# A change to a kernel

A Trainium2 kernel in Tile. Each change is traced through the code before it is run; then its result is given, and at the end why.

## The inputs

From the reference program:

~~~python
D_MODEL = 1024
BATCH = 1
SEQ = 512
DEPTH = 2
N_MEM = 256
EPS = 1e-6
NEG_INF = -1e30
HEAD_DIM = 64
ROPE_DIM = HEAD_DIM // 4
ROPE_THETA = 500000.0
A_HEADS = 8
A_WIDTH = A_HEADS * HEAD_DIM
MOBA_BLOCK = 256
MOBA_TOPK = 3
MOBA_QCHUNK = 32
B_GROUPS = 8
B_WIDTH = B_GROUPS * HEAD_DIM
GMLP_CHUNK = 128
GLA_HEADS = 4
GLA_DK = (D_MODEL // 2) // GLA_HEADS
GLA_DV = D_MODEL // GLA_HEADS
GLA_LOWRANK = 16
GLA_TAU = 16.0
GLA_CHUNK = 64
X_HEADS = 4
X_HEAD_DIM = D_MODEL // X_HEADS
D_FF = -(-8 * D_MODEL // (3 * 256)) * 256
EV_IN = 3 * A_WIDTH + 2 * B_WIDTH
OD_IN = 2 * GLA_HEADS * GLA_DK + 2 * GLA_HEADS * GLA_DV
kernel_name = 'hybrid_moba_gmlp_gla_trunk'
~~~

The reference program's inputs, by name, type and shape:

~~~text
x: float32 [1, 512, 1024]
mem: float32 [1, 256, 1024]
positions: int32 [1, 512]
norm_mix: float32 [2, 1024]
norm_mem_q: float32 [2, 1024]
norm_mem_kv: float32 [2, 1024]
norm_ffn: float32 [2, 1024]
ev_w_in: float32 [1, 1024, 2560]
ev_q_gain: float32 [1, 64]
ev_k_gain: float32 [1, 64]
ev_w_s: float32 [1, 8, 128, 128]
ev_b_s: float32 [1, 8, 128]
ev_ln_g: float32 [1, 8, 64]
ev_ln_b: float32 [1, 8, 64]
ev_w_out: float32 [1, 1024, 1024]
od_w_in: float32 [1, 1024, 3072]
od_w_g1: float32 [1, 1024, 16]
od_w_g2: float32 [1, 16, 512]
od_b_g: float32 [1, 512]
od_o_gain: float32 [1, 4, 256]
od_w_out: float32 [1, 1024, 1024]
xa_w_q: float32 [2, 1024, 1024]
xa_w_kv: float32 [2, 1024, 2048]
xa_q_gain: float32 [2, 256]
xa_k_gain: float32 [2, 256]
xa_w_out: float32 [2, 1024, 1024]
ffn_w_gu: float32 [2, 1024, 5632]
ffn_w_down: float32 [2, 2816, 1024]
~~~

## The kernel

This version passes the check below. Parts that the changes do not touch are left out, as marked.

~~~python
from collections import deque
from contextlib import ExitStack
from decimal import Decimal
import concourse.bass as bass
import concourse.tile as tile
from concourse import mybir
from concourse._compat import with_exitstack
F32 = mybir.dt.float32
F32R = mybir.dt.float32r
BF16 = mybir.dt.bfloat16
I32 = mybir.dt.int32
AF = mybir.ActivationFunctionType
ALU = mybir.AluOpType
AX = mybir.AxisListType
PSUM = bass.MemoryType.PSUM
P = 128
T = 512
NT = T // P
D = 1024
KD = D // P
MEM = 256
FF = 2816
EPS = 1e-6
INV_FREQ = [1.0, 0.1939227432012558, 0.03760603070259094, 0.007292664609849453,
            0.0014142135623842478, 0.00027424818836152554, 5.3182957344688475e-05,
            1.0313385246263351e-05]
TWO_PI_LO = 6.283185
def _inv_two_pi_pieces(n=6, bits=12):
    pi = Decimal("3.14159265358979323846264338327950288419716939937510")
    rest = int((Decimal(1) / (2 * pi)) * (Decimal(2) ** 120))
    out, pos = [], 120
    for _ in range(n):
        top = rest.bit_length()
        sh = max(top - bits, 0)
        hi = rest >> sh
        out.append(float(hi) * 2.0 ** (sh - pos))
        rest -= hi << sh
    return out
class Slots:
    def __init__(self, pool, n):
        self.pool, self.free_list = pool, deque(range(n))
        self.owner, self.count = {}, 0
    def get(self, shape=(P, T), dtype=F32):
        i = self.free_list.popleft()
        self.count += 1
        t = self.pool.tile(list(shape), dtype, tag=f"slot{i}", name=f"slot{i}_{self.count}")
        self.owner[id(t)] = (i, t)
        return t
    def free(self, *ts):
        for t in ts:
            i, _ = self.owner.pop(id(t))
            self.free_list.append(i)
@with_exitstack
def trunk(ctx: ExitStack, tc: tile.TileContext, io, out):
    nc = tc.nc
    V, A, G, PE = nc.vector, nc.scalar, nc.gpsimd, nc.tensor
    cp = ctx.enter_context(tc.tile_pool(name="const", bufs=1))
    wp = ctx.enter_context(tc.tile_pool(name="wts", bufs=3))
    tp = ctx.enter_context(tc.tile_pool(name="tmp", bufs=5))
    sp = ctx.enter_context(tc.tile_pool(name="small", bufs=8))
    pm = ctx.enter_context(tc.tile_pool(name="pmm", bufs=4, space=PSUM))
    pa = ctx.enter_context(tc.tile_pool(name="patt", bufs=2, space=PSUM))
    slp = ctx.enter_context(tc.tile_pool(name="slots", bufs=1))
    sl = Slots(slp, NSLOTS)
    def ps_mm():
        return pm.tile([P, T], F32, tag="mm", name="ps_mm")
    def ps_s():
        return pa.tile([P, T], F32, tag="s", name="ps_s")
    def ps_t():
        return pa.tile([P, T], F32, tag="t", name="ps_t")
    banks = {"m": ps_mm, "s": ps_s, "t": ps_t}
    def tmp(dtype=F32, tag="tmp", bufs=TMP):
        return tp.tile([P, T], dtype, tag=tag, name=tag, bufs=bufs)
    def small(n, dtype=F32, bufs=8):
        return sp.tile([P, n], dtype, tag=f"s{n}", name=f"s{n}", bufs=bufs)
    def split(h, l, src, scale=None):
        if scale is None:
            A.activation(h, src, AF.Copy)
            V.tensor_tensor(l, src, h.bitcast(F32), ALU.subtract)
        else:
            A.activation(h, src, AF.Copy, scale=scale)
            V.scalar_tensor_tensor(l, src, scale, h.bitcast(F32), ALU.mult, ALU.subtract)
    def split_slots(src, scale=None):
        h, l = sl.get(dtype=F32R), sl.get(dtype=F32R)
        split(h, l, src, scale)
        return h, l
    def load_w(ap, shape):
        raw = wp.tile(shape, F32, tag="raw", name="raw", bufs=NRAW)
        nc.sync.dma_start(raw, ap)
        return split_w(raw, shape)
    def split_w(raw, shape):
        h = wp.tile(shape, F32R, tag="wh", name="wh", bufs=NWH)
        l = wp.tile(shape, F32R, tag="wl", name="wl", bufs=NWL)
        split(h, l, raw)
        return h, l
    def mm3(ps, ah, al, bh, bl, start, stop):
        PE.matmul(ps, ah, bh, start=start, stop=False)
        PE.matmul(ps, ah, bl, start=False, stop=False)
        PE.matmul(ps, al, bh, start=False, stop=stop)
    def transpose(ps, src):
        PE.transpose(ps, src, ident)
    def rsqrt_cols(src, n, scale):
        m = small(n)
        V.tensor_scalar(m, src, scale, EPS, ALU.mult, ALU.add)
        r = small(n)
        G.tensor_tensor(r, m, mhalf[:, :n], ALU.pow)
        return r
    ident = cp.tile([P, P], F32, name="ident")
# ... lines 109 to 111 left out
    ones = cp.tile([P, 1], F32, name="ones")
    V.memset(ones, 1.0)
    ones_r = cp.tile([P, P], F32R, name="ones_r")
    V.tensor_scalar(ones_r, ident, 0.0, 1.0, ALU.mult, ALU.add)
    mhalf = cp.tile([P, 16], F32, name="mhalf")
    V.memset(mhalf, -0.5)
    rows_a = cp.tile([16, P], F32, name="rows_a")
    nc.scalar.dma_start(rows_a, io["norm_mix"].rearrange("l (k p) -> (l k) p", p=P))
    x_t = [[sl.get(), sl.get()] for _ in range(NT)]
    first = io["ev_w_in"][0].rearrange("(k p) c -> p k c", p=P)[:, 0:2, 2048:2048 + T]
    first_w = wp.tile([P, 2, T], F32, tag="raw", name="raw", bufs=NRAW)
# ... lines 123 to 127 left out
    rows = cp.tile([P, P], F32, name="rows")
    r0 = {}
    n = 0
    with tc.issue_after(made.ins):
# ... lines 132 to 148 left out
        pos_i = cp.tile([P, NT], I32, name="pos_i")
        nc.gpsimd.dma_start(pos_i, io["positions"].rearrange("b (t p) -> p (b t)", p=P))
        rgain = cp.tile([P, 2, 16], F32, name="rgain")
        nc.gpsimd.dma_start(rgain[:, 0, :], io["ev_q_gain"][0:1, 0:16].to_broadcast([P, 16]))
        params = nc.gpsimd.dma_start(rgain[:, 1, :], io["ev_k_gain"][0:1, 0:16].to_broadcast([P, 16]))
    pca = cp.tile([P, 16], F32, name="pca")
    ps = ps_t()
    PE.transpose(ps[:, :16], rows_a, ident[:16, :16])
    V.tensor_copy(pca, ps[:, :16])
    pc = cp.tile([P, nrow], F32, name="pc")
    def pcol(name, i):
        if name == "norm_mix":
            return pca[:, i:i + 1]
        return pc[:, r0[name] + i:r0[name] + i + 1]
# ... lines 163 to 165 left out
    ss4 = cp.tile([P, NT, 2], F32, name="ss4")
    def squares(hf):
        for t in range(NT):
            j = tmp()
            A.activation(j, x_t[t][hf], AF.Square, accum_out=ss4[:, t, hf:hf + 1])
    squares(0)
    for k in range(KD):
        ps = banks[XP[k]]()
# ... lines 174 to 184 left out
    def rb_of(rcol):
# ... lines 186 to 191 left out
        ps = ps_t()
        PE.matmul(ps, ones_r, dh, start=True, stop=False)
        PE.matmul(ps, ones_r, dl, start=False, stop=True)
        rb = tp.tile([P, T], F32, tag="rb", name="rb", bufs=1)
        A.activation(rb, ps, AF.Copy)
        return rb
    def col_sums(ps, src):
        for t in range(NT):
            PE.matmul(ps[:, t:t + 1], src[:, t * P:(t + 1) * P], ones, start=True, stop=True)
# ... lines 201 to 206 left out
    nm = Norm()
    nm.h, nm.l, nm.rcol, nm.rb = hH, hL, rcol, rb
    def prep(nm, m, gcol):
        h, l = split_slots(xT[m], gcol)
        nm.h.append(h)
        nm.l.append(l)
        sum_squares(nm, m)
    def sum_squares(nm, m):
        if m == 0:
            nm.acc = sl.get()
            A.activation(nm.acc, xT[m], AF.Square)
        else:
            sq = tmp()
            A.activation(sq, xT[m], AF.Square)
            V.tensor_tensor(nm.acc, nm.acc, sq, ALU.add)
    def prep7(nm, m, gcol):
        y = sl.get((P, 2, MEM))
        yf = y.rearrange("p a b -> p (a b)")
        A.activation(yf, xT[m], AF.Copy, scale=gcol)
        nm.y.append(y)
        if len(nm.y) == 2:
            blocks7(nm, *nm.y)
            nm.y = []
    def blocks7(nm, y0, y1):
        first = len(nm.ops) % 2 == 0
        h, l = [[sl.get((P, 2, MEM), F32R) for _ in range(3)] for _ in range(2)]
        split(h[0][:, 0, :], l[0][:, 0, :], y0[:, 0, :])
        e = sl.get((P, 2, MEM))
        V.tensor_tensor(e[:, 0, :], y0[:, 1, :], y1[:, 1, :], ALU.subtract)
        V.tensor_tensor(e[:, 1, :], e[:, 0, :], y0[:, 0, :], ALU.subtract)
        if first:
            nm.e4 = sl.get((P, 2, MEM))
        V.tensor_tensor(nm.e4[:, 0 if first else 1, :], y1[:, 0, :], e[:, 1, :], ALU.add)
        V.tensor_tensor(y0[:, 1, :], y0[:, 0, :], y0[:, 1, :], ALU.subtract)
        split(h[1], l[1], y1)
        split(h[0][:, 1, :], l[0][:, 1, :], y0[:, 1, :])
        split(h[2], l[2], e)
        sl.free(y0, y1, e)
        op = {"A11": (h[0], l[0], 0), "S3": (h[0], l[0], 1), "A12": (h[1], l[1], 0), "A22": (h[1], l[1], 1),
              "S1": (h[2], l[2], 0), "S2": (h[2], l[2], 1)}
        nm.ops.append(op)
        nm.slots += h + l
        if not first:
            h4, l4 = sl.get((P, 2, MEM), F32R), sl.get((P, 2, MEM), F32R)
            split(h4, l4, nm.e4)
            sl.free(nm.e4)
            nm.slots += [h4, l4]
            for i in range(2):
                nm.ops[-2 + i]["S4"] = (h4, l4, i)
    def finish(nm, row=True):
        ps = ps_t()
        col_sums(ps, nm.acc)
        sl.free(nm.acc)
        nm.rcol = rsqrt_cols(ps[:, :NT], NT, 1.0 / D)
        if row:
            nm.rb = rb_of(nm.rcol)
    def new_norm():
        nm = Norm()
        nm.h, nm.l = [], []
        nm.y, nm.ops, nm.slots = [], [], []
        return nm
    def free_norm(nm):
        sl.free(*nm.h)
        sl.free(*nm.l)
    def wview(w):
        return w.rearrange("(k p) c -> p k c", p=P)
    def ws_tile(wv, c0, bh, bl, k0=0):
        nk = len(bh)
        wh, wl = load_w(wv[:, k0:k0 + nk, c0:c0 + P], [P, nk, P])
        ps = ps_mm()
        for k in range(nk):
            mm3(ps, wh[:, k, :], wl[:, k, :], bh[k], bl[k], k == 0, k == nk - 1)
        return ps
    def gemm_as(load, ah, al, ntok, evac):
        nk = len(ah)
        pss = [ps_mm() for _ in range(ntok)]
        for kc in range(nk // 2):
            wh, wl = load(kc)
            for t in range(ntok):
                for kk in range(2):
                    k = kc * 2 + kk
                    st, sp_ = k == 0, k == nk - 1
                    a, b = ah[k][:, t * P:(t + 1) * P], al[k][:, t * P:(t + 1) * P]
                    PE.matmul(pss[t], a, wh[:, kk, :], start=st, stop=False)
                    PE.matmul(pss[t], b, wh[:, kk, :], start=False, stop=False)
                    PE.matmul(pss[t], a, wl[:, kk, :], start=False, stop=sp_)
                if kc == nk // 2 - 1:
                    evac(t, pss[t])
    def as_loader(wv, c0, k0=0):
        def load(kc):
            return load_w(wv[:, k0 + 2 * kc:k0 + 2 * kc + 2, c0:c0 + T], [P, 2, T])
        return load
    def mm7(wv, c0, c1, w, ops, sink, tick):
        n2 = len(ops) // 2
        def block(kh, c, p):
            return wv[:, 4 * p + kh:4 * p + kh + 3:2, c:c + w]
        def load(kh, c, p):
            raw = wp.tile([P, 2, T], F32, tag="raw", name="raw", bufs=NRAW)
            nc.sync.dma_start(raw[:, :, 0:w], block(kh, c, p))
            return raw
        def new_hl():
            return (wp.tile([P, 2, T], F32R, tag="wh", name="wh", bufs=NWH),
                    wp.tile([P, 2, T], F32R, tag="wl", name="wl", bufs=NWL))
        q = []
        for p in range(n2):
            q.append([sl.get(), sl.get()])
            for i in range(2):
                k = 4 * p + 2 * i
                nc.sync.dma_start(q[p][i][:, 0:w], wv[:, k, c1:c1 + w])
                nc.gpsimd.dma_start(q[p][i][:, 0:w], wv[:, k, c0:c0 + w], accum_op=ALU.add)
        pa_, pc_, pb_ = [[banks[g]() for _ in range(2)] for g in "mst"]
        def raw_block(kh, c):
            def get(p):
                raw = load(kh, c, p)
                h, l = new_hl()
                split(h[:, :, 0:w], l[:, :, 0:w], raw[:, :, 0:w])
                return h, l
            return get
        def chain_sum(kh=None, c=None):
            def get(p):
                h, l = new_hl()
                for i in range(2):
                    split(h[:, i, 0:w], l[:, i, 0:w], q[p][i][:, 0:w])
                    if kh is not None:
                        nc.gpsimd.dma_start(q[p][i][:, 0:w], wv[:, 4 * p + kh + 2 * i, c:c + w],
                                            accum_op=ALU.add)
                if kh is None:
                    sl.free(*q[p])
                return h, l
            return get
        b12 = []
        for p in range(n2):
            b12.append(wp.tile([P, 2, T], F32, tag="b12", name="b12", bufs=2))
            nc.sync.dma_start(b12[p][:, :, 0:w], block(0, c1, p))
            nc.gpsimd.dma_start(b12[p][:, :, 0:w], block(1, c1, p), accum_op=ALU.add)
        def t3(p):
            h, l = new_hl()
            split(h[:, :, 0:w], l[:, :, 0:w], b12[p][:, :, 0:w])
            return h, l
        def product(acc, first, get, name, end):
            for p in range(n2):
                h, l = get(p)
                tick()
                for i in range(2):
                    oh, ol, j = ops[2 * p + i][name]
                    st, sp_ = first and p == 0 and i == 0, p == n2 - 1 and i == 1
                    for t in range(2):
                        o = acc[t][:, 0:w]
                        ah, al = oh[:, j, t * P:(t + 1) * P], ol[:, j, t * P:(t + 1) * P]
                        PE.matmul(o, ah, h[:, i, 0:w], start=st, stop=False, skip_group_check=True)
                        PE.matmul(o, al, h[:, i, 0:w], start=False, stop=False, skip_group_check=True)
                        PE.matmul(o, ah, l[:, i, 0:w], start=False, stop=sp_, skip_group_check=True)
                        if sp_:
                            sink(end, t, o)
        product(pa_, True, raw_block(0, c0), "A11", "m")
        product(pb_, True, raw_block(1, c0), "A12", "b")
        product(pc_, True, chain_sum(1, c1), "S1", "q")
        product(pc_, False, raw_block(1, c1), "S4", "c")
        product(pa_, False, chain_sum(1, c0), "S2", "u")
        product(pa_, False, t3, "S3", "v")
        product(pa_, False, chain_sum(), "A22", "a")
    def mem_prep(l):
        mh, ml, rss = [], [], []
        ss = [small(2), small(2)]
        for hf in range(2):
            r = [sl.get(), sl.get()]
            for mt in range(2):
                nc.sync.dma_start(r[mt], io["mem"][0, mt * P:(mt + 1) * P, hf * T:(hf + 1) * T])
            for mt in range(2):
                j = sl.get()
                A.activation(j, r[mt], AF.Square, accum_out=ss[mt][:, hf:hf + 1])
                sl.free(j)
            for k2 in range(2):
                ps = ps_s()
                for kk in range(2):
                    k = 2 * k2 + kk
                    for mt in range(2):
                        transpose(ps[:, kk * MEM + mt * P:kk * MEM + (mt + 1) * P],
                                  r[mt][:, k * P:(k + 1) * P])
                h, l_ = sl.get((P, 2, MEM), F32R), sl.get((P, 2, MEM), F32R)
                for kk in range(2):
                    split(h[:, kk, :], l_[:, kk, :], ps[:, kk * MEM:(kk + 1) * MEM],
                          pcol("norm_mem_kv", l * KD + 4 * hf + 2 * k2 + kk))
                mh.append(h)
                ml.append(l_)
            sl.free(*r)
        for mt in range(2):
            s1 = small(1)
            V.tensor_tensor(s1, ss[mt][:, 0:1], ss[mt][:, 1:2], ALU.add)
            rs = cp.tile([P, 1], F32, name=f"rs{l}{mt}")
            V.tensor_copy(rs, rsqrt_cols(s1, 1, 1.0 / D))
            r2 = cp.tile([P, 1], F32, name=f"rs2{l}{mt}")
            V.scalar_tensor_tensor(r2, rs, 1.0 / 256, rs, ALU.mult, ALU.mult)
            rss.append((rs, r2))
        return mh, ml, rss
    def kv_proj(l, mh, ml, rss):
        wv = wview(io["xa_w_kv"][l])
        ah = [mh[k // 2][:, k % 2, :] for k in range(KD)]
        al = [ml[k // 2][:, k % 2, :] for k in range(KD)]
        kh, kl = [], []
        vh = [[None, None], [None, None]]
        vl = [[None, None], [None, None]]
        def keys(half):
            kn = [None, None]
            def evac_k(mt, ps):
# ... lines 412 to 420 left out
                for hh in range(2):
                    V.tensor_scalar(kn[mt][:, hh * MEM:(hh + 1) * MEM], ps[:, hh * MEM:(hh + 1) * MEM],
                                    r[:, hh:hh + 1], None, ALU.mult)
            gemm_as(as_loader(wv, half * T), ah, al, 2, evac_k)
            return kn
        def turn(kn):
            for hh in range(2):
                ps = banks[KV_TURN[l]]()
                for dt in range(2):
                    for mt in range(2):
                        transpose(ps[:, dt * MEM + mt * P:dt * MEM + (mt + 1) * P],
                                  kn[mt][:, hh * MEM + dt * P:hh * MEM + (dt + 1) * P])
                h, l_ = sl.get((P, 2, MEM), F32R), sl.get((P, 2, MEM), F32R)
                for dt in range(2):
                    split(h[:, dt, :], l_[:, dt, :], ps[:, dt * MEM:(dt + 1) * MEM], gkq[l][:, dt:dt + 1])
                kh.append(h)
                kl.append(l_)
            sl.free(*kn)
        def values(half):
            def evac_v(mt, ps):
                vh[mt][half], vl[mt][half] = split_slots(ps, rss[mt][0])
            gemm_as(as_loader(wv, D + half * T), ah, al, 2, evac_v)
        kn = []
        for stage in ("K0", "K1", "T0", "V0", "T1", "V1"):
# ... lines 445 to 455 left out
    def drain(g):
        for last in g:
            pass
        return last
    def out_part(w, k0, ch, cl, done=None):
        for m2 in range(KD // 2):
            out_tiles(wview(w), k0, ch, cl, m2, done)
    def out_tiles(wv, k0, ch, cl, m2, done):
        nk = len(ch)
        wh, wl = load_w(wv[:, k0:k0 + nk, m2 * 2 * P:(m2 + 1) * 2 * P], [P, nk, 2 * P])
        for mm in range(2):
            m = 2 * m2 + mm
            ms = slice(mm * P, (mm + 1) * P)
            ps = ps_mm()
            for k in range(nk):
                mm3(ps, wh[:, k, ms], wl[:, k, ms], ch[k], cl[k], k == 0, k == nk - 1)
            V.tensor_tensor(xT[m], ps, xT[m], ALU.add)
            if done is not None:
                done(m)
    def out_last(w, k0, ch, cl, nm, gname, l, seven=False):
        make = prep7 if seven else prep
        out_part(w, k0, ch, cl, lambda m: make(nm, m, pcol(gname, l * KD + m)))
        if not seven:
            finish(nm)
    wv = wview(io["ev_w_in"][0])
    conH, conL = [None] * 8, [None] * 8
    ps = ps_t()
    PE.transpose(ps[:, :nrow], rows[:nrow, :], ident[:nrow, :nrow])
    V.tensor_copy(pc, ps[:, :nrow])
    colq = cp.tile([P, 1], F32, name="colq")
# ... lines 486 to 489 left out
    for l in range(2):
        g = cp.tile([P, 2], F32, name=f"gkq{l}")
# ... lines 492 to 494 left out
    ang = cp.tile([P, 1, NT, 8], F32, name="ang")
    posf = cp.tile([P, NT], F32, name="posf")
# ... lines 497 to 500 left out
    NP_ = len(pieces)
    parts = cp.tile([P, 2, NT * 8], F32R, name="parts")
# ... lines 503 to 505 left out
    NR = 2 * NT * 8
# ... lines 507 to 511 left out
    prodr = sl.get((P, NP_, NR))
    def frac(dst, src, ti, tr):
        V.tensor_copy(ti, src)
        V.tensor_copy(tr, ti)
        V.tensor_tensor(dst, src, tr, ALU.subtract)
    frac(prod, prod, prodi, prodr)
    rev = cp.tile([P, 2, NT * 8], F32, name="rev")
    V.tensor_reduce(rev[:, 0, :], prod.rearrange("p i (a n) -> p n (i a)", a=2), AX.X, ALU.add)
    sl.free(prod, prodi, prodr)
    ri = cp.tile([P, 2 * NT * 8], I32, name="ri")
    rr = cp.tile([P, 2 * NT * 8], F32, name="rr")
# ... lines 523 to 526 left out
    sc = cp.tile([P, 2, NT, 8], F32, name="sc")
    A.activation(sc.rearrange("p a t j -> p a (t j)"), rev, AF.Sin, scale=TWO_PI_LO)
    tab = cp.tile([P, 2, NT, 4, 8], F32, name="tab")
# ... lines 530 to 537 left out
    def qk_group(g):
        view = wv[:, :, 0:1024].rearrange("p k (s c) -> p k s c", s=2)
        qn = [None] * NT
        def load(kc):
            return load_w4(view[:, 2 * kc:2 * kc + 2, :, g * 256:(g + 1) * 256])
        def load_w4(ap):
            raw = wp.tile([P, 2, T], F32, tag="raw", name="raw", bufs=NRAW)
            for kk in range(2):
                nc.sync.dma_start(raw[:, kk, :].rearrange("p (s c) -> p s c", s=2), ap[:, kk])
            return split_w(raw, [P, 2, T])
# ... lines 548 to 562 left out
                def bc(ap, n):
                    return ap.unsqueeze(1).to_broadcast([P, 4, n])
# ... lines 565 to 572 left out
    def qk_turn(qn, new_ps):
        res = []
        for b in range(4):
            ps = new_ps()
            for t in range(NT):
                transpose(ps[:, t * P:(t + 1) * P], qn[t][:, b * P:(b + 1) * P])
            res.append(split_slots(ps, colq if b < 2 else None))
        sl.free(*qn)
        return res
    def moba_pair(j, qk):
        for pr in (j % 2,):
# ... lines 584 to 586 left out
            for par in range(2):
# ... lines 588 to 617 left out
                for gi, grp in enumerate(((0,), (1, 3), (2,))):
# ... lines 619 to 627 left out
                    if gi < 3:
                        hl = wp.tile([P, 2, T], F32R, tag="b12", name="b12", bufs=2)
# ... lines 630 to 652 left out
    maskneg = cp.tile([P, P], BF16, name="maskneg")
    identb = cp.tile([P, P], BF16, name="identb")
    V.tensor_copy(identb, ident)
    mz = sp.tile([P, P], F32, tag="cm", name="mz", bufs=1)
# ... lines 657 to 662 left out
    uT, qn, qk, st = [], {}, {}, {}
    def gating_rows():
        lng, lnb = sl.get(), sl.get()
        with tc.issue_after(params.ins):
            gating_row_loads(lng, lnb)
        st["ln"] = lng, lnb
    def gating_row_loads(lng, lnb):
        nc.gpsimd.dma_start(lng, io["ev_ln_g"].rearrange("l g d -> l (g d)").to_broadcast([P, T]))
        nc.gpsimd.dma_start(lnb, io["ev_ln_b"].rearrange("l g d -> l (g d)").to_broadcast([P, T]))
# ... lines 672 to 716 left out
    def gating_u(m):
        ps = ws_tile(wv, 1536 + m * P, nm.h, nm.l)
        u = sl.get()
        V.tensor_tensor(u, ps, nm.rb, ALU.mult)
        A.activation(u, u, AF.Gelu)
        uT.append(u)
# ... lines 723 to 747 left out
    def values():
        def evac(t, ps):
            vP[t] = [sl.get(dtype=F32R), sl.get(dtype=F32R)]
            for hf in range(2):
                src = ps[:, hf * MEM:(hf + 1) * MEM].rearrange("p (r e c) -> p r e c", r=2, e=2)
                dst = vP[t][hf].rearrange("p (r b c) -> p r b c", r=2, b=4)
                for e in range(2):
                    split(dst[:, :, 3 * e, :], dst[:, :, 1 + e, :], src[:, :, e, :], nm.rcol[:, t:t + 1])
        gemm_as(as_loader(wv, 1024), nm.h, nm.l, NT, evac)
    def run(token):
        if token == "rows":
            gating_rows()
        elif token == "ws":
            gating_weights()
        elif token == "pv":
            gating_v()
        elif token[0] == "u":
            gating_u(int(token[1]))
        elif token[0] == "x":
            mix(int(token[1]))
        elif token == "v":
            values()
        elif token[0] == "q":
            qn[int(token[1])] = qk_group(int(token[1]))
        elif token[0] == "t":
            qk[int(token[1])] = qk_turn(qn[int(token[1])], banks[token[2]])
        elif token[0] == "a":
            moba_pair(int(token[1]), qk[int(token[1]) // 2])
        elif token == "free":
            free_norm(nm)
        elif token == "mem":
            st["kv"] = kv_proj(0, *mem_prep(0))
        elif token == "k":
            st["kvout"] = next(st["kv"])
        elif token == "out":
            out_part(io["ev_w_out"][0], 4, conH[4:], conL[4:])
            sl.free(*conH[4:])
            sl.free(*conL[4:])
# ... lines 786 to 790 left out
    nm = new_norm()
# ... lines 792 to 794 left out
    def cross(l, nm, kv):
        kh, kl, vh, vl = kv
        wv = wview(io["xa_w_q"][l])
        r2 = None
        oH, oL = [], []
        for hd in range(4):
            qH, qL = [], []
            acc = sl.get()
            for dt in range(2):
# ... lines 804 to 807 left out
                if dt == 0:
                    A.activation(acc, ps, AF.Square)
                else:
                    sq = tmp()
                    A.activation(sq, ps, AF.Square)
                    V.tensor_tensor(acc, acc, sq, ALU.add)
            if hd == 3:
                free_norm(nm)
            if r2 is None:
                r2 = cp.tile([P, NT], F32, tag="r2", name=f"r2_{l}")
                V.scalar_tensor_tensor(r2, nm.rcol, 1.0 / 256, nm.rcol, ALU.mult, ALU.mult)
            pst = ps_s()
            col_sums(pst, acc)
            sl.free(acc)
            a = small(NT)
            V.tensor_tensor(a, pst[:, :NT], r2, ALU.mult)
# ... lines 824 to 826 left out
            for tt in range(2):
                ps = ps_s()
                for i in range(2):
                    t = tt * 2 + i
                    o = ps[:, i * MEM:(i + 1) * MEM]
                    for dt in range(2):
                        qh_, ql_ = qH[dt][:, t * P:(t + 1) * P], qL[dt][:, t * P:(t + 1) * P]
                        mm3(o, qh_, ql_, kh[hd][:, dt, :], kl[hd][:, dt, :], dt == 0, dt == 1)
                mx = small(2)
                V.tensor_reduce(mx, ps.rearrange("p (a m) -> p a m", a=2), AX.X, ALU.max, negate=True)
                nb = small(2)
                V.tensor_tensor(nb, mx, rq[:, tt * 2:tt * 2 + 2], ALU.mult)
                pp = sl.get()
                su = small(2)
                for i in range(2):
                    t = tt * 2 + i
                    A.activation(pp[:, i * MEM:(i + 1) * MEM], ps[:, i * MEM:(i + 1) * MEM], AF.Exp,
                                 scale=rq[:, t:t + 1], bias=nb[:, i:i + 1], accum_out=su[:, i:i + 1])
                ri_ = small(2)
                V.reciprocal(ri_, su)
# ... lines 847 to 853 left out
            for kb in range(2):
# ... lines 855 to 858 left out
                h, l_ = sl.get(dtype=F32R), sl.get(dtype=F32R)
                split(h, l_, ps)
                pth.append(h)
                ptl.append(l_)
# ... lines 863 to 872 left out
            sl.free(*ptl)
        sl.free(*kh)
        sl.free(*kl)
        for mt in range(2):
            sl.free(*vh[mt])
            sl.free(*vl[mt])
        nn = new_norm()
        out_part(io["xa_w_out"][l], 0, oH[:4], oL[:4])
        out_last(io["xa_w_out"][l], 4, oH[4:], oL[4:], nn, "norm_ffn", l, True)
        sl.free(*oH)
        sl.free(*oL)
        return nn
    blocks_ff = [(0, 4), (4, 6), (6, 10), (10, 14), (14, 18), (18, 22)]
    class Ffn:
        def __init__(self, l, nm):
            self.wv, self.nm = wview(io["ffn_w_gu"][l]), nm
            self.gh, self.gl = {}, {}
            self.todo = deque([None, self.squares(0), self.squares(4)])
        def squares(self, m):
            def go():
                for i in range(m, m + 4):
                    sum_squares(self.nm, i)
                if m == 4:
                    finish(self.nm, False)
            return go
        def tick(self):
            if self.todo:
                f = self.todo.popleft()
                if f is not None:
                    f()
        def flush(self):
            while self.todo:
                self.tick()
        def up(self, b):
            nm = self.nm
            j0, j1 = blocks_ff[b]
            w = (j1 - j0) * P
            M, Q, U, G2 = {}, {}, {}, {}
            def scaled(dst, src, t, g):
                V.scalar_tensor_tensor(dst, src, nm.rcol[:, t:t + 1], g, ALU.mult, ALU.mult)
            def sink(what, t, ps):
                if what in ("m", "q", "c"):
                    x = sl.get()
                    {"m": M, "q": Q, "c": U}[what][t] = x
                    A.activation(x[:, :w], ps, AF.Copy)
                elif what == "b":
                    V.tensor_tensor(M[t][:, :w], M[t][:, :w], ps, ALU.add)
                    A.activation(M[t][:, :w], M[t][:, :w], AF.Silu, scale=nm.rcol[:, t:t + 1])
                elif what == "u":
                    V.tensor_tensor(U[t][:, :w], U[t][:, :w], ps, ALU.subtract)
                    scaled(U[t][:, :w], U[t][:, :w], t, M[t][:, :w])
                    sl.free(M[t])
                elif what == "v":
                    V.tensor_tensor(Q[t][:, :w], Q[t][:, :w], ps, ALU.subtract)
                else:
                    g = sl.get()
                    A.activation(g[:, :w], ps, AF.Silu, scale=nm.rcol[:, 2 + t:3 + t])
                    scaled(Q[t][:, :w], Q[t][:, :w], 2 + t, g[:, :w])
                    sl.free(g)
            mm7(self.wv, j0 * P, FF + j0 * P, w, nm.ops, sink, self.tick)
            hid = [U[0], U[1], Q[0], Q[1]]
            def turn(j):
                def go():
                    ps = ps_t()
                    for t in range(NT):
                        transpose(ps[:, t * P:(t + 1) * P], hid[t][:, (j - j0) * P:(j - j0 + 1) * P])
                    self.gh[j], self.gl[j] = split_slots(ps)
                    if j == j1 - 1:
                        sl.free(*hid)
                return go
            self.todo += [None] + [turn(j) for j in range(j0, j1)]
        def hidden(self, js):
            return [self.gh[j] for j in js], [self.gl[j] for j in js]
        def down(self, wd, b, done=None):
            js = range(*blocks_ff[b])
            def part(m2):
                def go():
                    gh, gl = self.hidden(js)
                    out_tiles(wd, js[0], gh, gl, m2, done)
                    if m2 == KD // 2 - 1:
                        sl.free(*gh)
                        sl.free(*gl)
                return go
            for m2 in range(KD // 2):
                self.todo += [None, part(m2)]
    def ffn_mid(l, nm, nn, gname, ln):
        wd = wview(io["ffn_w_down"][l])
        f = Ffn(l, nm)
        nb = len(blocks_ff)
        for b in range(nb):
            f.up(b)
            f.down(wd, b, (lambda m: prep(nn, m, pcol(gname, ln * KD + m))) if b == nb - 1 else None)
        sl.free(*nm.slots)
        f.flush()
        finish(nn)
    def ffn_last(l, nm):
        wd = wview(io["ffn_w_down"][l])
        f = Ffn(l, nm)
        nb = len(blocks_ff)
        xk = [[None, None] for _ in range(NT)]
        def turn_x(t, hf):
            def go():
                ps = ps_t()
                for i in range(4):
                    transpose(ps[:, i * P:(i + 1) * P], xT[hf * 4 + i][:, t * P:(t + 1) * P])
                xk[t][hf] = sl.get()
                A.activation(xk[t][hf], ps, AF.Copy)
            return go
        for b in range(nb):
            f.up(b)
            if b < nb - 2:
                f.down(wd, b)
            elif b == nb - 2:
                f.todo += [turn_x(t, hf) for t in range(NT) for hf in range(2)]
        sl.free(*nm.slots)
        f.flush()
        sl.free(*xT)
        js = range(blocks_ff[nb - 2][0], FF // P)
        gh, gl = f.hidden(js)
        for hf in range(2):
            def evac(t, ps):
                V.tensor_tensor(xk[t][hf], ps, xk[t][hf], ALU.add)
                nc.sync.dma_start(out[0, t * P:(t + 1) * P, hf * T:(hf + 1) * T], xk[t][hf])
            gemm_as(as_loader(wd, hf * T, k0=js[0]), gh, gl, NT, evac)
    nm = cross(0, nm, kv)
    nn = new_norm()
    ffn_mid(0, nm, nn, "norm_mix", 1)
    nm = nn
    wv = wview(io["od_w_in"][0])
    g1s = sl.get((P, KD, 48), F32R)
    V.memset(g1s.bitcast(F32), 0.0)
    g1r = sl.get((P, KD, 16))
    nc.scalar.dma_start(g1r, wview(io["od_w_g1"][0]))
    A.activation(g1s[:, :, 0:16], g1r, AF.Copy)
    V.tensor_tensor(g1s[:, :, 32:48], g1r, g1s[:, :, 0:16].bitcast(F32), ALU.subtract)
    w2r = sl.get()
    nc.scalar.dma_start(w2r[0:16, :], io["od_w_g2"][0])
# ... lines 1010 to 1016 left out
    V.tensor_copy(w2s[32:48, :], w2h[0:16, :].bitcast(F32))
    V.tensor_tensor(w2s[64:80, :], w2r[0:16, :], w2h[0:16, :].bitcast(F32), ALU.subtract)
    sl.free(w2r)
    cm = sp.tile([P, 2, 64], F32, tag="cm", name="cm", bufs=1)
# ... lines 1021 to 1024 left out
    cmi = cp.tile([P, P], I32, name="cmi")
# ... lines 1026 to 1030 left out
    def gate_low():
        ps = ps_mm()
        for k in range(KD):
            if k > 0:
                PE.matmul(ps[0:16, :], g1s[:, k, 0:16], nm.l[k], start=False, stop=False)
            PE.matmul(ps[0:48, :], g1s[:, k, 0:48], nm.h[k], start=k == 0, stop=k == KD - 1)
            if k == 0:
                PE.matmul(ps[0:16, :], g1s[:, k, 0:16], nm.l[k], start=False, stop=False)
        sl.free(g1r, g1s)
        zl = tmp()
        A.activation(zl[0:16, :], ps[32:48, :], AF.Copy)
        z1 = tmp()
        V.tensor_tensor(z1[0:16, :], ps[0:16, :], zl[0:16, :], ALU.add)
        V.tensor_tensor(z1[0:16, :], z1[0:16, :], nm.rb[0:16, :], ALU.mult)
        zh = tmp(F32R)
        A.activation(zh[0:16, :], z1[0:16, :], AF.Copy)
        V.tensor_copy(zst[0:16, :], zh[0:16, :].bitcast(F32))
        V.tensor_tensor(zst[32:48, :], z1[0:16, :], zh[0:16, :].bitcast(F32), ALU.subtract)
        V.tensor_copy(zst[64:80, :], zh[0:16, :].bitcast(F32))
    def gate_decays():
# ... lines 1051 to 1055 left out
        for hd in range(4):
            ps = ps_t()
            PE.matmul(ps, w2s[:, hd * P:(hd + 1) * P], zst, start=True, stop=True)
            zb, e = sl.get(), sl.get()
            V.tensor_scalar(zb, ps, pcol("od_b_g", hd), None, ALU.add)
            V.scalar_tensor_tensor(e, zb, -1.0, zb, ALU.mult, ALU.max)
            zbs.append(zb)
# ... lines 1063 to 1104 left out
        ps = ps_t()
# ... lines 1106 to 1110 left out
    def gla_v(pr):
        def evac(t, ps):
            gv[pr][t], gvl[pr][t] = split_slots(ps, nm.rcol[:, t:t + 1])
        gemm_as(as_loader(wv, 1024 + pr * T), nm.h, nm.l, NT, evac)
    def gla_r(hd):
        rT = []
        for dv in range(2):
            ps = ws_tile(wv, 2048 + (2 * hd + dv) * P, nm.h, nm.l)
            r = sl.get()
            V.tensor_tensor(r, ps, nm.rb, ALU.mult)
            A.activation(r, r, AF.Silu)
            rT.append(r)
        hs["r", hd] = rT
    def gla_core(hd):
# ... lines 1125 to 1130 left out
        ps = ps_t()
# ... lines 1132 to 1134 left out
            def qv(q_):
                return q_[i][:, t % 2, :].rearrange("p (b j) -> p b j", b=3)[:, 0:3:2, :]
# ... lines 1137 to 1142 left out
        st, sH, sL = None, None, None
        pso = None
        for c in range(8):
# ... lines 1146 to 1153 left out
            if c > 0:
                ql = slice(par * 64, par * 64 + P)
                mm3(o, qpH[t // 2][:, t % 2, ql], qpL[t // 2][:, t % 2, ql], sH, sL, False, par == 1)
            if c < 7:
                psd = ps_s()
                ks = slice(t * P, (t + 1) * P)
                mm3(psd[:, :MEM], ksH[rs, ks], ksL[rs, ks], vh_[t][rs, vs], vl_[t][rs, vs], True, True)
                sn = tp.tile([P, MEM], F32, tag="st", name="st", bufs=2)
                if c == 0:
                    V.tensor_copy(sn, psd[:, :MEM])
                else:
                    V.scalar_tensor_tensor(sn, st, ep[:, c * 64 + 63:c * 64 + 64], psd[:, :MEM],
                                           ALU.mult, ALU.add)
                st = sn
                sH = tp.tile([P, MEM], F32R, tag="sH", name="sH", bufs=2)
                sL = tp.tile([P, MEM], F32R, tag="sL", name="sL", bufs=2)
                split(sH, sL, sn)
            if par == 1 and t % 2 == 1:
                ss = small(2)
                for i in range(2):
# ... lines 1174 to 1186 left out
        for dv in range(2):
            ps = ps_t()
            for t in range(NT):
                c0 = (t % 2) * MEM + dv * P
                transpose(ps[:, t * P:(t + 1) * P], osb[t // 2][:, c0:c0 + P])
            V.scalar_tensor_tensor(rT[dv], ps, pcol("od_o_gain", 2 * hd + dv), rT[dv], ALU.mult, ALU.mult)
            h, l_ = split_slots(rT[dv])
            oH.append(h)
# ... lines 1195 to 1200 left out
    def run_gla(token):
        if token == "z":
            gate_low()
        elif token == "g":
            gate_decays()
        elif token[0] == "Q":
            gla_qk(int(token[1]))
        elif token[0] == "V":
            gla_v(int(token[1]))
        elif token[0] == "R":
            gla_r(int(token[1]))
        elif token[0] == "S":
            gla_core(int(token[1]))
        elif token == "free":
            free_norm(nm)
        elif token == "out":
            out_part(io["od_w_out"][0], 0, oH[:4], oL[:4])
        elif token == "mem":
            hs["kv"] = kv_proj(1, *mem_prep(1))
        elif token == "k":
            hs["kvout"] = next(hs["kv"])
    for token in GLA_ORDER.split():
        run_gla(token)
    kv = hs["kvout"]
    nn = new_norm()
    out_last(io["od_w_out"][0], 4, oH[4:], oL[4:], nn, "norm_mem_q", 1)
    sl.free(*oH)
    sl.free(*oL)
    nm = nn
    nm = cross(1, nm, kv)
    ffn_last(1, nm)
NSLOTS = 72
TMP = 3
NRAW = 2
NWL = 3
NWH = 3
XP = "mmmmstst"
KV_TURN = "ms"
ORDER = ("rows ws pv u0 u1 u2 u3 mem q0 x0 x1 x2 x3 t0t v a0 q1 a1 free k k t1m a2 a3 "
         "k k k k out")
GLA_ORDER = "z g Q0 R0 V0 S0 Q1 R1 S1 Q2 V1 R2 S2 Q3 R3 free S3 out mem k k k k k k"
_INS = ["x", "mem", "positions", "norm_mix", "norm_mem_q", "norm_mem_kv", "norm_ffn",
        "ev_w_in", "ev_q_gain", "ev_k_gain", "ev_w_s", "ev_b_s", "ev_ln_g", "ev_ln_b", "ev_w_out",
        "od_w_in", "od_w_g1", "od_w_g2", "od_b_g", "od_o_gain", "od_w_out",
        "xa_w_q", "xa_w_kv", "xa_q_gain", "xa_k_gain", "xa_w_out", "ffn_w_gu", "ffn_w_down"]
def kernel(**inputs):
    import numpy as np
    import concourse.bacc as bacc
    from concourse.bass_utils import run_bass_kernel_spmd
    nc = bacc.Bacc("TRN2", target_bir_lowering=False, num_devices=1)
    arrays, io = {}, {}
    for name in _INS:
        a = np.ascontiguousarray(inputs[name])
        arrays[f"in_{name}"] = a
        io[name] = nc.dram_tensor(f"in_{name}", a.shape, mybir.dt.from_np(a.dtype), kind="ExternalInput").ap()
    out = nc.dram_tensor("out_dram", (1, T, D), F32, kind="ExternalOutput").ap()
    with tile.TileContext(nc, schedule_with_timeline_sim=True) as tc:
        trunk(tc, io, out)
    r = run_bass_kernel_spmd(nc, [arrays], core_ids=[0])
    return r.results[0]["out_dram"]
~~~

## The check

Each version is built for the chip and then run in the instruction-level simulator with its race detector on. The run must end, and the outputs must be finite and agree with the reference within bounds. A version can fail by a data race, a semaphore race, a deadlock, NaN or inf, wrong values, a read of memory that it has not written, or a refusal by the build. The simulator fills memory that was never written with NaN and refuses most reads of bytes that still belong to an earlier tile. Tile gives a tile its slot at its first write; tiles of one tag take their slots in the order in which the code first writes them, while other ready work may be reordered; a deadlock over slots is found when the kernel is built.

## Change 1, to the kernel above

~~~diff
--- before.py
+++ after.py
@@ -296,75 +296,106 @@
         def load(kc):
             return load_w(wv[:, k0 + 2 * kc:k0 + 2 * kc + 2, c0:c0 + T], [P, 2, T])
         return load
-    def mm7(wv, c0, c1, w, ops, sink, tick):
-        n2 = len(ops) // 2
-        def block(kh, c, p):
-            return wv[:, 4 * p + kh:4 * p + kh + 3:2, c:c + w]
-        def load(kh, c, p):
-            raw = wp.tile([P, 2, T], F32, tag="raw", name="raw", bufs=NRAW)
-            nc.sync.dma_start(raw[:, :, 0:w], block(kh, c, p))
-            return raw
-        def new_hl():
-            return (wp.tile([P, 2, T], F32R, tag="wh", name="wh", bufs=NWH),
-                    wp.tile([P, 2, T], F32R, tag="wl", name="wl", bufs=NWL))
-        q = []
-        for p in range(n2):
-            q.append([sl.get(), sl.get()])
-            for i in range(2):
-                k = 4 * p + 2 * i
-                nc.sync.dma_start(q[p][i][:, 0:w], wv[:, k, c1:c1 + w])
-                nc.gpsimd.dma_start(q[p][i][:, 0:w], wv[:, k, c0:c0 + w], accum_op=ALU.add)
-        pa_, pc_, pb_ = [[banks[g]() for _ in range(2)] for g in "mst"]
-        def raw_block(kh, c):
-            def get(p):
-                raw = load(kh, c, p)
-                h, l = new_hl()
-                split(h[:, :, 0:w], l[:, :, 0:w], raw[:, :, 0:w])
+    def pinned(dst, src):
+        tc.keep_in_program_order(nc.sync.dma_start(dst, src))
+    class Step:
+        def __init__(self, load, get, mm):
+            self.load, self.get, self.mm = load, get, mm
+    class Mm7:
+        def __init__(self, wv, c0, c1, w, ops, sink):
+            self.wv, self.c0, self.c1, self.w, self.ops, self.sink = wv, c0, c1, w, ops, sink
+            self.n2 = 2
+            self.q, self.b12, self.banks = [], [], {}
+        def block(self, kh, c, p):
+            return self.wv[:, 4 * p + kh:4 * p + kh + 3:2, c:c + self.w]
+        def load_sum(self, i):
+            q, w = sl.get(), self.w
+            self.q.append(q)
+            pinned(q[:, 0:w], self.wv[:, 2 * i, self.c1:self.c1 + w])
+            nc.gpsimd.dma_start(q[:, 0:w], self.wv[:, 2 * i, self.c0:self.c0 + w], accum_op=ALU.add)
+        def load_b12(self, p):
+            t, w = wp.tile([P, 2, T], F32, tag="b12", name="b12", bufs=2), self.w
+            self.b12.append(t)
+            pinned(t[:, :, 0:w], self.block(0, self.c1, p))
+            nc.gpsimd.dma_start(t[:, :, 0:w], self.block(1, self.c1, p), accum_op=ALU.add)
+        def steps(self, nxt):
+            w, n2 = self.w, self.n2
+            def bank(g):
+                if g not in self.banks:
+                    self.banks[g] = [banks[g]() for _ in range(2)]
+                return self.banks[g]
+            def split_new(src):
+                h = wp.tile([P, 2, T], F32R, tag="wh", name="wh", bufs=NWH)
+                l = wp.tile([P, 2, T], F32R, tag="wl", name="wl", bufs=NWL)
+                if isinstance(src, list):
+                    for i in range(2):
+                        split(h[:, i, 0:w], l[:, i, 0:w], src[i][:, 0:w])
+                else:
+                    split(h[:, :, 0:w], l[:, :, 0:w], src[:, :, 0:w])
                 return h, l
-            return get
-        def chain_sum(kh=None, c=None):
-            def get(p):
-                h, l = new_hl()
-                for i in range(2):
-                    split(h[:, i, 0:w], l[:, i, 0:w], q[p][i][:, 0:w])
-                    if kh is not None:
-                        nc.gpsimd.dma_start(q[p][i][:, 0:w], wv[:, 4 * p + kh + 2 * i, c:c + w],
-                                            accum_op=ALU.add)
-                if kh is None:
-                    sl.free(*q[p])
-                return h, l
-            return get
-        b12 = []
-        for p in range(n2):
-            b12.append(wp.tile([P, 2, T], F32, tag="b12", name="b12", bufs=2))
-            nc.sync.dma_start(b12[p][:, :, 0:w], block(0, c1, p))
-            nc.gpsimd.dma_start(b12[p][:, :, 0:w], block(1, c1, p), accum_op=ALU.add)
-        def t3(p):
-            h, l = new_hl()
-            split(h[:, :, 0:w], l[:, :, 0:w], b12[p][:, :, 0:w])
-            return h, l
-        def product(acc, first, get, name, end):
+            def raw_block(kh, c):
+                raws = {}
+                def load(p):
+                    raws[p] = wp.tile([P, 2, T], F32, tag="raw", name="raw", bufs=NRAW)
+                    pinned(raws[p][:, :, 0:w], self.block(kh, c, p))
+                return load, lambda p: split_new(raws.pop(p))
+            def chain_sum(kh=None, c=None):
+                def get(p):
+                    q = self.q[2 * p:2 * p + 2]
+                    hl = split_new(q)
+                    if kh is None:
+                        sl.free(*q)
+                    else:
+                        for i in range(2):
+                            nc.gpsimd.dma_start(q[i][:, 0:w], self.wv[:, 4 * p + kh + 2 * i, c:c + w],
+                                                accum_op=ALU.add)
+                    return hl
+                return None, get
+            def product(g, first, weights, name, end):
+                load, get = weights
+                def mm(p, hl):
+                    h, l = hl
+                    acc = bank(g)
+                    for i in range(2):
+                        oh, ol, j = self.ops[2 * p + i][name]
+                        st, sp_ = first and p == 0 and i == 0, p == n2 - 1 and i == 1
+                        for t in range(2):
+                            o = acc[t][:, 0:w]
+                            ah, al = oh[:, j, t * P:(t + 1) * P], ol[:, j, t * P:(t + 1) * P]
+                            PE.matmul(o, ah, h[:, i, 0:w], start=st, stop=False, skip_group_check=True)
+                            PE.matmul(o, al, h[:, i, 0:w], start=False, stop=False, skip_group_check=True)
+                            PE.matmul(o, ah, l[:, i, 0:w], start=False, stop=sp_, skip_group_check=True)
+                            if sp_:
+                                self.sink(end, t, o)
+                return [Step(None if load is None else (lambda p=p: load(p)), lambda p=p: get(p),
+                             lambda hl, p=p: mm(p, hl)) for p in range(n2)]
+            c0, c1 = self.c0, self.c1
+            res = (product("m", True, raw_block(0, c0), "A11", "m")
+                   + product("s", True, chain_sum(1, c1), "S1", "q")
+                   + product("t", True, raw_block(1, c0), "A12", "b")
+                   + product("m", False, chain_sum(1, c0), "S2", "u")
+                   + product("s", False, raw_block(1, c1), "S4", "c")
+                   + product("m", False, (None, lambda p: split_new(self.b12[p])), "S3", "v")
+                   + product("m", False, chain_sum(), "A22", "a"))
+            def also(i, f):
+                before = res[i].load
+                res[i].load = lambda: (before() if before else None, f())
             for p in range(n2):
-                h, l = get(p)
-                tick()
-                for i in range(2):
-                    oh, ol, j = ops[2 * p + i][name]
-                    st, sp_ = first and p == 0 and i == 0, p == n2 - 1 and i == 1
-                    for t in range(2):
-                        o = acc[t][:, 0:w]
-                        ah, al = oh[:, j, t * P:(t + 1) * P], ol[:, j, t * P:(t + 1) * P]
-                        PE.matmul(o, ah, h[:, i, 0:w], start=st, stop=False, skip_group_check=True)
-                        PE.matmul(o, al, h[:, i, 0:w], start=False, stop=False, skip_group_check=True)
-                        PE.matmul(o, ah, l[:, i, 0:w], start=False, stop=sp_, skip_group_check=True)
-                        if sp_:
-                            sink(end, t, o)
-        product(pa_, True, raw_block(0, c0), "A11", "m")
-        product(pb_, True, raw_block(1, c0), "A12", "b")
-        product(pc_, True, chain_sum(1, c1), "S1", "q")
-        product(pc_, False, raw_block(1, c1), "S4", "c")
-        product(pa_, False, chain_sum(1, c0), "S2", "u")
-        product(pa_, False, t3, "S3", "v")
-        product(pa_, False, chain_sum(), "A22", "a")
+                also(6 + p, lambda p=p: self.load_b12(p))
+            if nxt is not None:
+                for i in range(4):
+                    also(10 + i, lambda i=i: nxt.load_sum(i))
+            return res
+    def run_steps(steps, tick):
+        hl, n = {}, len(steps)
+        for s in range(-LEAD, n):
+            if 0 <= s + LEAD < n and steps[s + LEAD].load is not None:
+                steps[s + LEAD].load()
+            if 0 <= s + AHEAD < n:
+                hl[s + AHEAD] = steps[s + AHEAD].get()
+            if s >= 0:
+                steps[s].mm(hl.pop(s))
+                tick(s)
     def mem_prep(l):
         mh, ml, rss = [], [], []
         ss = [small(2), small(2)]
@@ -886,7 +917,7 @@
     class Ffn:
         def __init__(self, l, nm):
             self.wv, self.nm = wview(io["ffn_w_gu"][l]), nm
-            self.gh, self.gl = {}, {}
+            self.gh, self.gl, self.turns = {}, {}, {}
             self.todo = deque([None, self.squares(0), self.squares(4)])
         def squares(self, m):
             def go():
@@ -903,6 +934,20 @@
         def flush(self):
             while self.todo:
                 self.tick()
+        def run(self, ended):
+            mms = [self.up(b) for b in range(len(blocks_ff))]
+            for i in range(4):
+                mms[0].load_sum(i)
+            steps = []
+            for i, m in enumerate(mms):
+                steps += m.steps(mms[i + 1] if i + 1 < len(mms) else None)
+            def tick(s):
+                if s % 14 == 13:
+                    b = s // 14
+                    self.todo += [None] + self.turns[b]
+                    ended(b)
+                self.tick()
+            run_steps(steps, tick)
         def up(self, b):
             nm = self.nm
             j0, j1 = blocks_ff[b]
@@ -911,15 +956,15 @@
             def scaled(dst, src, t, g):
                 V.scalar_tensor_tensor(dst, src, nm.rcol[:, t:t + 1], g, ALU.mult, ALU.mult)
             def sink(what, t, ps):
-                if what in ("m", "q", "c"):
+                if what in ("m", "q", "u"):
                     x = sl.get()
-                    {"m": M, "q": Q, "c": U}[what][t] = x
+                    {"m": M, "q": Q, "u": U}[what][t] = x
                     A.activation(x[:, :w], ps, AF.Copy)
                 elif what == "b":
                     V.tensor_tensor(M[t][:, :w], M[t][:, :w], ps, ALU.add)
                     A.activation(M[t][:, :w], M[t][:, :w], AF.Silu, scale=nm.rcol[:, t:t + 1])
-                elif what == "u":
-                    V.tensor_tensor(U[t][:, :w], U[t][:, :w], ps, ALU.subtract)
+                elif what == "c":
+                    V.tensor_tensor(U[t][:, :w], ps, U[t][:, :w], ALU.subtract)
                     scaled(U[t][:, :w], U[t][:, :w], t, M[t][:, :w])
                     sl.free(M[t])
                 elif what == "v":
@@ -929,10 +974,9 @@
                     A.activation(g[:, :w], ps, AF.Silu, scale=nm.rcol[:, 2 + t:3 + t])
                     scaled(Q[t][:, :w], Q[t][:, :w], 2 + t, g[:, :w])
                     sl.free(g)
-            mm7(self.wv, j0 * P, FF + j0 * P, w, nm.ops, sink, self.tick)
-            hid = [U[0], U[1], Q[0], Q[1]]
             def turn(j):
                 def go():
+                    hid = [U[0], U[1], Q[0], Q[1]]
                     ps = ps_t()
                     for t in range(NT):
                         transpose(ps[:, t * P:(t + 1) * P], hid[t][:, (j - j0) * P:(j - j0 + 1) * P])
@@ -940,7 +984,8 @@
                     if j == j1 - 1:
                         sl.free(*hid)
                 return go
-            self.todo += [None] + [turn(j) for j in range(j0, j1)]
+            self.turns[b] = [turn(j) for j in range(j0, j1)]
+            return Mm7(self.wv, j0 * P, FF + j0 * P, w, nm.ops, sink)
         def hidden(self, js):
             return [self.gh[j] for j in js], [self.gl[j] for j in js]
         def down(self, wd, b, done=None):
@@ -959,9 +1004,8 @@
         wd = wview(io["ffn_w_down"][l])
         f = Ffn(l, nm)
         nb = len(blocks_ff)
-        for b in range(nb):
-            f.up(b)
-            f.down(wd, b, (lambda m: prep(nn, m, pcol(gname, ln * KD + m))) if b == nb - 1 else None)
+        f.run(lambda b: f.down(wd, b, (lambda m: prep(nn, m, pcol(gname, ln * KD + m)))
+                               if b == nb - 1 else None))
         sl.free(*nm.slots)
         f.flush()
         finish(nn)
@@ -978,12 +1022,12 @@
                 xk[t][hf] = sl.get()
                 A.activation(xk[t][hf], ps, AF.Copy)
             return go
-        for b in range(nb):
-            f.up(b)
+        def ended(b):
             if b < nb - 2:
                 f.down(wd, b)
             elif b == nb - 2:
                 f.todo += [turn_x(t, hf) for t in range(NT) for hf in range(2)]
+        f.run(ended)
         sl.free(*nm.slots)
         f.flush()
         sl.free(*xT)
@@ -1229,9 +1273,11 @@
     nm = nn
     nm = cross(1, nm, kv)
     ffn_last(1, nm)
-NSLOTS = 72
+NSLOTS = 70
+LEAD = 5
+AHEAD = 2
 TMP = 3
-NRAW = 2
+NRAW = 3
 NWL = 3
 NWH = 3
 XP = "mmmmstst"
~~~

### Trace

1. The diff in order.
- `mm7` goes. `pinned`, `Step`, `Mm7` and `run_steps` replace it. They touch tags raw, b12, wh and wl, slots for q, and banks m/s/t.
- Product order becomes A11, S1, A12, S2, S4, S3, A22, two steps each: locals 0,1 / 2,3 / 4,5 / 6,7 / 8,9 / 10,11 / 12,13.
- `Ffn.run` makes one list of 84 steps, with `tick` after each step's matmuls.
- The sink swaps the roles of "u" and "c". `turn` builds `hid` late, and `turns[b]` stores the closures.
- `ffn_mid` and `ffn_last` call `f.run`.
- NSLOTS goes 72 to 70, NRAW 2 to 3, with LEAD 5 and AHEAD 2.

2. Algebra. Before: M = A11 copy plus pb; Q = pc after S1; U = (S1+S4) - (A11+S2); Q then subtracts A11+S2+S3; the last read is pa with A22 added. Now "u" copies bank m after A11+S2 into U, and "c" does `V.tensor_tensor(U[t][:, :w], ps, U[t][:, :w], ALU.subtract)`, giving (S1+S4) - (A11+S2). "q" is sunk at local 3, before S4 enters bank s at 8. "v" is at 11. The values agree. The chain q is still used by S1, then S2, then A22, with W(1,c1) and W(1,c0) added in between. The sign is right.

3. Operands. The new subtract has one PSUM input and one SBUF input and writes SBUF, which VectorE may do. U is written by the ScalarE copy at local 7 and read at 9. M exists from local 1 and is silu'd at 5, before `scaled` at 9. `sl.free(M[t])` follows the last read.

4. PSUM bits. Bank m gets start=True only at A11 p=0, i=0; later products use start=False after a read. As the Trainium skill's page "PSUM — Partial Sum Buffer" states, vector and scalar accesses leave the bits alone and `last_mm` has no effect, so S2 adds onto A11. Banks s and t start at S1 and A12. Each accumulator is its own bank, so no foreign `first_mm` clears it.

5. Is rcol there in time? `todo` is [None, squares(0), squares(4)], popped at ticks 0, 1, 2. `finish` sets `nm.rcol` after mm 2; its first reader is the "b" sink at mm 5. Closed by `if m == 4: finish(self.nm, False)`.

6. Pipeline by hand. s=-5: load 0. s=-4: load 1. s=-2: get 0. s=-1: load 4, get 1. s=0: load 5, get 2, mm 0. s=1: load for step 6, which `also(6 + p)` makes b12[0], then get 3, mm 1. s=2: b12[1], get 4. s=3: load 8, get 5. s=4: load 9, get 6. s=8: get 10 reads b12[0], loaded at s=1. s=9: load of the next block's step 0, get 11. s=83: mm 83, no load or get. `raws.pop(p)` always follows its load. The `before` captured in `also` is local to each call, so no late binding occurs.

7. Next block's q: `also(10 + i)` fires at s=5,6,7,8 and appends four slots in order i = 0..3. k = 2i equals the old 4p+2i'. Block 0's four come from `mms[0].load_sum(i)` before the steps. The first read is get(2) at local s=0, after all four. The accumulate into q follows the load through the tile dependency.

8. Can raw (3) be held by a later get? At load 4, raws 0 and 1 are live, making 3. At load 5, raw 0 was released by get 0. At load 8 (s=3), raw 4 was split at s=2. Out tiles at ticks 5, 7, 9, 11 split at once; with 8 and 9 live at tick 5, the third slot is free. After the two-tile block, ticks 3, 5, 7, 9 carry the parts: at load 9, only raw 8 is unsplit. Every slot a pinned load needs is released earlier in program order. b12: get 10 and 11 release at s=8,9, the next load is at s=15.

9. wh/wl (3): get(s+2) before mm(s) leaves h(s), h(s+1), h(s+2), exactly 3. An out tile in tick(s) takes the slot that mm(s) released; its own matmuls come before get(s+3), which takes that slot from the free pool. No cycle.

10. Banks. Tag mm: 2 for the block plus one out tile at a time, of 4. Tag s: 2, held locals 2..9, nobody else in the FFN. Tag t: A12 holds both over locals 4,5. For a four-tile block the entries are None at 13, turns at 0..3, then parts: turns end before mm 4. The sum is 1+4+8 = 13 entries popped by tick 11, so nothing carries over.

11. Question: in `ffn_last` after block 4, eight `turn_x` follow the turns, so tick(4) asks for a t bank between mm 4 and mm 5. That transpose must wait until step 5 and its "b" sink. Step 5 needs nothing from it: its weights were split at s=3, and its accumulators were first written at mm 4. The old code also had a turn at tick 3 between the two A12 halves. Ready work may be passed ahead, so this is no cycle by itself. Is a pinned load stuck behind it? Block 5 is the last: nxt is None and its last load is at s=4, before tick(4). Closed.

12. Slots in the FFN: xT 8, nm.slots 4·6+4 = 28, so 36. Entering a middle block: hid 4, q 4, making 44. Turns and M and Q raise it to 56 at local 3, then hid frees to 52. Four next q's and U give 58 at local 8. M frees (56), q frees (52), the last part frees 8 (44). g adds one briefly. Block 5 of the last layer: 52 after local 3, turn_x and U give 59 at local 8, ending at 56. Both are under 70.

13. Slots elsewhere with 70: `out_last` with prep7 holds xT 8, oH/oL 16, earlier op slots 22, plus e4, e, y's and h/l 10, so 56. The peaks in the even mixer and in GLA lie partly in omitted lines (gla_core, gla_qk, mix, gating_v and others), so they cannot be formed; an excess there would be an IndexError at build. SBUF space: two slots fewer give 4096 B and one more raw tile costs 4096 B, so it is neutral.

14. End of run: at s=83 `todo` receives the turns and `ended(5)`; `sl.free(*nm.slots)` comes after the last matmul on them, then `flush` runs turns and downs. Late `hid` reads U and Q filled by local 13. In `ffn_last` the turns of block 5 fill gh before `f.hidden(js)`. xT is updated only by parts after block 0, and squares ran in block 0. `tc.keep_in_program_order` has no printed definition; nothing printed contradicts its use.

15. Weighing: no fault was found in the values, deadlock or lifetime traces. The riskiest new access is the chain of `turn_x` in bank t at tick(4), closed by the absence of later pinned loads there and by get(5) at s=3. The remaining doubt is the 70-slot peak in unseen mixer lines and the pinning call. The forecast is that the version passes.

Verdict before the run: it passes the check (chance of passing: 82 in 100).

### Result

The version passed the check.

## Why change 1 passed

A near version deadlocked:

~~~text
DeadlockException: Deadlock detected!
Tile slot40_455_7149 (needed by I-7153, InstMemset from kernel.py::1137) is waiting for a slot of tag 'slot40' of pool 'slots' (bufs=1); all of that tag's slots are held by slot40_281_3974.
Tile slot58_458_7152 (needed by I-7158, InstMemset from kernel.py::1137) is waiting for a slot of tag 'slot58' of pool 'slots' (bufs=1); all of that tag's slots are held by slot58_284_3977.
Tile slot57_456_7150 (needed by I-7157, InstMemset from kernel.py::1137) is waiting for a slot of tag 'slot57' of pool 'slots' (bufs=1); all of that tag's slots are held by slot57_282_3975.
[cut]
~~~

From that version to this one:

~~~diff
--- before.py
+++ after.py
@@ -1274,9 +1274,9 @@
     nm = cross(1, nm, kv)
     ffn_last(1, nm)
-NSLOTS = 72
+NSLOTS = 70
 LEAD = 5
 AHEAD = 2
 TMP = 3
-NRAW = 2
+NRAW = 3
 NWL = 3
 NWH = 3
~~~

The easiest place to break is tag raw at tick 5 of a block after the first. Raws 8 and 9 are loaded at s=3 and s=4 but split only by get(8) and get(9), at s=6 and s=7. In between, the tick pops an `out_tiles` part, whose `load_w` needs another raw slot. `NRAW = 3` supplies it. Tick 11 is alike when the block before had four tiles: the next block's raws 0 and 1 wait while a part is popped. Block 5 of the last layer is the exception at tick 5, since it pops `turn_x` and no part.

With `NRAW = 2` a cycle follows. The part's raw waits for split 8 to release raw 8. Split 8 must write its "wh" tile, which comes after the part's "wh" in that tag's order, and the part's "wh" waits for the part's raw. The deciding rule is the stated one: tiles of one tag are first written in code order.

The near version has `NRAW = 2` and `NSLOTS = 72` and deadlocked. Its message names slots (slot40, slot58, slot57) wanted by memsets and held by older tiles. Likely these are downstream of the stuck feed-forward; the printed part does not name raw or wh. Giving up two slots of 2048 B pays for one raw of 4096 B.

The kernel before the change held with `NRAW = 2` because each `get` loaded and split its raw before `tick()`.

On a chip. No chip run of this version is shown, and a pass in the simulator leaves that open.

The trace in hindsight. The forecast was right. Step 8 decided it: "with 8 and 9 live at tick 5, the third slot is free". It did not ask what two slots would do, and it did not examine tick 11, where two raws also wait.

Step 15 is false in "The riskiest new access is the chain of `turn_x`": it is the part's raw load at ticks 5 and 11, kept right by `NRAW = 3`.

Step 8 is false in "At load 4, raws 0 and 1 are live, making 3": get 0 has split raw 0, so raw 1 is live and load 4 makes 2.

Step 13 is false in "earlier op slots 22" and "so 56": three calls of six plus one h4/l4 pair give 20, so 54.

The pass settles the doubts of steps 13 and 14 about 70 slots over left-out lines and the pinning call, for this build.

To carry over. When loads are issued ahead of their splits, count the loaded but unsplit tiles at each point where other work takes the same tag, and follow the code order of the split's output tag for a cycle.
